# A change to a kernel

A Trainium2 kernel in raw Bass. Each change is traced through the code before it is run; then its result is given, and at the end why.

## The inputs

From the reference program:

~~~python
D_MODEL = 1024
BATCH = 1
SEQ = 128
DEPTH = 2
DEC_BATCH = 1
DEC_SEQ = 2048
PAST_LEN = 128
GRID_W = 64
D_MIX = D_MODEL
BRANCH_W = D_MIX // 4
Q_BLOCK = 128
ROPE_THETA = 10000.0
EPS = 1e-6
MLA_V = 64
MLA_HEADS = BRANCH_W // MLA_V
MLA_NOPE = 64
MLA_ROPE = 32
MLA_QK = MLA_NOPE + MLA_ROPE
MLA_Q_RANK = 192
MLA_KV_RANK = 128
MLA_W = MLA_HEADS * MLA_V
SSD_P = 64
SSD_HEADS = BRANCH_W // SSD_P
SSD_W = SSD_HEADS * SSD_P
SSD_GROUPS = 2
SSD_N = 64
SSD_CONV = 3
SSD_CHUNK = 128
SSD_CONV_CH = SSD_W + 2 * SSD_GROUPS * SSD_N
CF_W = BRANCH_W
CF_K = 31
GQA_HD = 64
GQA_HEADS = BRANCH_W // GQA_HD
GQA_KV_HEADS = 2
GQA_W = GQA_HEADS * GQA_HD
SPLITS = (MLA_Q_RANK, MLA_KV_RANK, MLA_ROPE, MLA_W,
          SSD_CONV_CH, 2 * SSD_HEADS, SSD_W,
          CF_W, CF_W, CF_W,
          GQA_W, GQA_KV_HEADS * GQA_HD, GQA_KV_HEADS * GQA_HD, GQA_W)
IN_W = sum(SPLITS)
kernel_name = 'hybrid_diffusion_mla_ssd_conformer_gqa'
~~~

The reference program's inputs, by name, type and shape:

~~~text
x_prompt: float32 [1, 128, 1024]
x_sample: float32 [1, 2048, 1024]
cache_mla_ckv: float32 [1, 2, 128, 128]
cache_mla_krope: float32 [1, 2, 128, 32]
cache_gqa_k: float32 [1, 2, 128, 2, 64]
cache_gqa_v: float32 [1, 2, 128, 2, 64]
state_ssd: float32 [1, 2, 2, 4, 64, 64]
c: float32 [1, 1024]
c_ctx: float32 [1024]
w_mod: float32 [2, 1024, 3072]
b_mod: float32 [2, 3072]
norm_g: float32 [2, 1024]
w_in: float32 [2, 1024, 2920]
w_out: float32 [2, 1024, 1024]
mla_q_norm_g: float32 [2, 192]
mla_w_uq: float32 [2, 192, 384]
mla_kv_norm_g: float32 [2, 128]
mla_w_ukv: float32 [2, 128, 512]
mla_q_head_g: float32 [2, 96]
mla_k_head_g: float32 [2, 96]
ssd_conv_w: float32 [2, 3, 512]
ssd_conv_b: float32 [2, 512]
ssd_dt_bias: float32 [2, 2, 4]
ssd_a_log: float32 [2, 2, 4]
ssd_d: float32 [2, 4]
ssd_norm_g: float32 [2, 256]
cf_conv_w: float32 [2, 31, 256]
cf_conv_b: float32 [2, 256]
cf_ln_g: float32 [2, 256]
cf_ln_b: float32 [2, 256]
gqa_q_g: float32 [2, 64]
gqa_k_g: float32 [2, 64]
~~~

## The kernel

This version passes the check below. Parts that the changes do not touch are left out, as marked.

~~~python
from contextlib import ExitStack
import numpy as np
import concourse.bass as bass
from concourse import mybir
F32 = mybir.dt.float32
F32R = mybir.dt.float32r
I32 = mybir.dt.int32
ALU = mybir.AluOpType
ACT = mybir.ActivationFunctionType
AX = mybir.AxisListType
P = 128
D = 1024
DC = D // P
DEPTH = 2
LAT = 2048
NLAT = LAT // P
# ... lines 17 to 20 left out
GRID_W = 64
# ... lines 22 to 28 left out
QR, KVR, ROPE, NOPE, QK, HD = 192, 128, 32, 64, 96, 64
NH = 8
KEYS = (NLAT + 1) * P
NMLA = 4
PART_LOADS = ((32, 80), (32, 16))
KW = 31
def rope_table():
    def tab(dim):
        quarter = dim // 4
        inv = np.float32(THETA) ** (-np.arange(quarter, dtype=np.float32) / np.float32(quarter))
        row = np.repeat(np.arange(LAT // GRID_W), GRID_W).astype(np.float32)
# ... lines 40 to 50 left out
START = 1
# ... lines 52 to 75 left out
def emit(ins, sem, eng, value):
    ins.then_inc(sem, 1)
    eng.wait_ge(sem, value + START)
# ... lines 79 to 110 left out
class Scope:
    def __init__(self, nc, x, tag, banks=None):
        self.nc, self.x, self.tag, self.sems, self.banks = nc, x, tag, [], banks and banks.take()
    def sb(self, name, shape, dt=F32):
        return self.x.enter_context(self.nc.sbuf_tensor(f"{self.tag}_{name}", shape, dt))
    def ps(self, name, shape):
        return self.x.enter_context(self.nc.psum_tensor(f"{self.tag}_{name}", shape, F32))
# ... lines 118 to 132 left out
def constants(pool, K, M):
# ... lines 134 to 138 left out
    K.banks.set_up(pool, named=True)
    pool.sem_inc(M.ready, 1)
    step(pool.memset(K.ident2[:, :], 0.0))
    for base in (0, -HD):
        step(pool.affine_select(out=K.ident2[:, :], in_=K.ident2[:, :], compare_op=ALU.not_equal,
                                fill=1.0, base=base, pattern=[[-1, HD]], channel_multiplier=1))
# ... lines 145 to 148 left out
    K.banks.set_up(pool, named=False)
# ... lines 150 to 158 left out
        self.made, self.ready, self.zeroed, self.cond, self.tanhed, self.silued = (
            s.sem(n) for n in ("made", "ready", "zeroed", "cond", "tanhed", "silued"))
        self.w_loaded = [s.sem(f"w_loaded{i}") for i in range(4)]
        self.small, self.small_turned, self.used, self.rowed, self.turned, self.kept, self.steps, self.edged = (
            s.sem(n) for n in ("small", "small_turned", "used", "rowed", "turned", "kept", "steps", "edged"))
# ... lines 164 to 166 left out
        for (p0, p1), w in zip(QUAD, rows):
# ... lines 168 to 173 left out
GROUP = 2 * P
NGRP = LAT // GROUP
XC_CTX, YC_CTX = LAT + 1, LAT + KW // 2
# ... lines 177 to 179 left out
def load_weight_rows(sp, A, l, parts, c, raw, loaded):
    at = 0
# ... lines 182 to 184 left out
class InputWeights:
# ... lines 186 to 194 left out
    def add_parts(self, second):
        self.turned = [self.s.sb(f"turned{i}", [P, 2, DC, P], F32R) for i in range(2)]
        self.fw, self.fb = self.s.sb("fw", [P, 2, KW]), self.s.sb("fb", [P, 2])
        self.hi, self.lo = [self.s.sb("hi0", [P, DC, D], F32R)], [self.s.sb("lo0", [P, DC, D], F32R)]
        with self.s.nc.sbuf_tensor(f"{self.s.tag}_mod", [P, DC, 2 * D], F32) as mod:
# ... lines 200 to 212 left out
        self.X = s.sb("X", [P, 4, NT * P + 2])
# ... lines 214 to 217 left out
class OutputAhead:
    def __init__(self, nc, x, l, spare):
        s = Scope(nc, x, f"ahead{l}")
        with nc.sbuf_tensor(f"ahead{l}_mod", [P, DC, 2 * D], F32) as mod:
# ... lines 222 to 234 left out
def channels_phase(nc, A, K, S, l, xin, W, M):
    hi, lo, hi_next, lo_next = W.hi[0], W.lo[0], W.hi[1], W.lo[1]
    with ExitStack() as x:
# ... lines 238 to 242 left out
        XB = [s.sb(f"XB{i}", [P, 4, 2 + GROUP]) for i in range(2)]
        XY, XH = (W.raw[i][:, :].rearrange("p (f t) -> p f t", f=4) for i in (2, 3))
# ... lines 245 to 262 left out
        def evac_from(m, c):
            at = slice(c % 4 * P, (c % 4 + 1) * P)
# ... lines 265 to 272 left out
        def _(sp):
# ... lines 274 to 352 left out
            for g in range(NGRP + 1):
# ... lines 354 to 361 left out
                at = g * GROUP if g < NGRP else YC_CTX
# ... lines 363 to 455 left out
        def _(act):
# ... lines 457 to 493 left out
            def evac_x(g, j):
                n = len(subs(g)) * P
                at = 2 if g < NGRP else 3
# ... lines 497 to 574 left out
        def _(dve):
# ... lines 576 to 579 left out
            def rms_scale(m):
# ... lines 581 to 584 left out
                def newton(ins):
# ... lines 586 to 588 left out
                    else:
                        ins.then_inc(q["r_ready"], 1)
# ... lines 591 to 603 left out
            def conv_x(g):
                X, w_ = XB[g % 2], width(g)
# ... lines 606 to 615 left out
                for k in (0, 2):
                    for f in range(4):
# ... lines 618 to 620 left out
                        ins = dve.scalar_tensor_tensor(XY[:, f, 0:w_], X[:, f, k:k + w_], cw[:, f, k:k + 1], XY[:, f, 0:w_],
                                                       ALU.mult, ALU.add)
                        if final:
                            ins.then_inc(q["xy_ready"], 1)
# ... lines 625 to 634 left out
            def modulate():
# ... lines 636 to 641 left out
                dve.wait_ge(M.turned, 1 + START)
                for j in range(4):
                    at = slice(4 * j, 4 * j + 4)
# ... lines 645 to 647 left out
                ins = dve.tensor_tensor(K.mod[:, 0, :, 0:DC], K.mod[:, 0, :, 0:DC], M.ng[:, 0, :].unsqueeze(1).broadcast_to([P, 2, DC]), ALU.mult)
# ... lines 649 to 653 left out
            if first:
# ... lines 655 to 665 left out
                for m in range(2):
                    dve.wait_ge(q["turned"], m + 1 + START)
# ... lines 668 to 710 left out
def gates_phase(nc, A, K, S, l, W):
# ... lines 712 to 714 left out
    WIN = ALL // 2 + ALL % 2
    with ExitStack() as x:
# ... lines 717 to 728 left out
        loads = lambda n: h_loads(l, n)
# ... lines 730 to 766 left out
        def _(pe):
            for n in range(NT):
                pe.wait_ge(ht_loaded[n % 2], 16 * loads(n))
# ... lines 770 to 792 left out
        def _(dve):
# ... lines 794 to 796 left out
            def tap(i, k):
# ... lines 798 to 800 left out
                for f in range(2):
# ... lines 802 to 808 left out
                    ins = dve.scalar_tensor_tensor(y, win[i][:, f, k:k + WIN], fw[:, f, k:k + 1], y, ALU.mult, ALU.add)
                    if final:
                        ins.then_inc(q["conv_ready"], 1)
# ... lines 812 to 833 left out
def heads_phase(nc, A, K, S, l, W):
    hi, lo = W.hi[0], W.lo[0]
    NE = A_G + NDT
    with ExitStack() as x:
# ... lines 838 to 876 left out
        loads = lambda n: h_loads(l, NT + n)
        block = s.block()
        @block.sync
        def _(sp):
# ... lines 881 to 892 left out
            def load_piece(i):
                a, b = PIECES[i]
                sp.dma_start(early.X[:, :, a:b], S.XC[:, :, a:b].rearrange("f p t -> p f t")).then_inc(K.x_early[i], 16)
# ... lines 896 to 905 left out
            for n in range(NT + 2):
# ... lines 907 to 924 left out
                if n >= 2:
# ... lines 926 to 934 left out
                    for o in range(2):
                        part = slice(o * HD, (o + 1) * HD)
                        sp.dma_start(S.QG[o, :, :, :, tok].rearrange("k s r t -> r (k s) t"),
                                     GST[part, 0:2, :, :].rearrange("r k s t -> r (k s) t").bitcast(F32)).then_inc(q["g_stored"], 16)
                        sp.dma_start(S.KG[o, :, :, key].rearrange("s r t -> r s t"),
                                     GST[part, 2, :, :].bitcast(F32)).then_inc(q["g_stored"], 16)
# ... lines 941 to 961 left out
        def _(pe):
# ... lines 963 to 969 left out
            for n in range(NT + 2):
                if n < NT:
                    pe.wait_ge(ht_loaded[n % 2], 16 * loads(n))
# ... lines 973 to 994 left out
                if n < NT:
# ... lines 996 to 1001 left out
                    pe.transpose(bL[:, 2 * P:3 * P], ck[:, :], K.ident[:, :]).then_inc(q["s1_done"], 1)
        @block.scalar
        def _(act):
            def square(out, src, n, total):
                return act.activation(out, src, ACT.Square, scale=float(n) ** -0.5, accum_out=total)
            for n in range(NT + 2):
# ... lines 1008 to 1024 left out
                if n >= 2:
                    act.wait_ge(q["s3_done"], n - 1 + START)
                    act.wait_ge(q["q_stored"], 16 * (n - 2) + START)
                    act.activation(QST[:, 0, :, :], bQ[0:QK, :], ACT.Copy).then_inc(q["qst_ready"], 1)
                    act.wait_ge(q["k_stored"], 16 * (n - 2) + START)
                    act.activation(KST[:, 0, :, :], bR[0:QK, :], ACT.Copy).then_inc(q["kst_ready"], 1)
                    act.wait_ge(q["s5_done"], n - 1 + START)
                    act.wait_ge(q["g_stored"], 64 * (n - 2) + START)
                    act.activation(GST[:, :, 0, :], bG[:, 0:3 * P].rearrange("p (k t) -> p k t", k=3), ACT.Copy).then_inc(q["gst_ready"], 1)
                if n < NT:
# ... lines 1035 to 1042 left out
                    act.activation(LT[:, 2, :], bL[:, 2 * P:3 * P], ACT.Copy).then_inc(q["lt_ready"], 1)
        @block.vector
        def _(dve):
# ... lines 1046 to 1073 left out
            def heads(m):
                def rows(a, b_, w_):
# ... lines 1076 to 1124 left out
    before = [g for g in range(h % 2, h + 1, 2)]
    return l * 2 * (first + rest) + sum(first if g < NMLA else rest for g in before)
def scan_phase(nc, A, K, S, l, F, spare, early):
# ... lines 1128 to 1130 left out
    NR = 3
    BACK = [CTX] + list(range(NLAT - 1, -1, -1))
    FWD = [CTX] + list(range(NLAT))
    with ExitStack() as x:
        s = Scope(nc, x, f"scan{l}", K.banks)
        n8 = [P, NT, 8]
        XT = s.sb("XT", [P, NT, 3 * P])
# ... lines 1138 to 1142 left out
        R = [t[:, :].rearrange("p (a h t) -> p a h t", a=2, h=4) for t in spare[0:NR]]
# ... lines 1144 to 1160 left out
        X, dt, bias, al, dsk, si = early.X, early.dt, early.bias, early.al, early.dsk, early.si
# ... lines 1162 to 1175 left out
        def piece(n):
            at = conv_at(n, 1)
# ... lines 1178 to 1182 left out
        def diagonal(ap, h):
            rows = slice(h // 2 * HD, h // 2 * HD + HD)
# ... lines 1185 to 1219 left out
        def _(pool):
            zero = Chain(pool, q["zeroed"])
# ... lines 1222 to 1224 left out
            pool.dma_start(F.Q1[0:QK, :], S.QM[0, 0, :, 0:LAT]).then_inc(K.qk_loaded[0][0], 16)
            K.banks.set_back(pool)
            pool.wait_ge(q["c_stored"], 80 + START)
            pool.dma_start(F.K1[0:QK, :], S.KM[0, 0, :, 0:KEYS]).then_inc(K.qk_loaded[0][0], 16)
            pool.wait_ge(K.qk_loaded[0][0], head_loads(l, 0, 0))
        @block.tensor
        def _(pe):
            def turn(i):
# ... lines 1233 to 1236 left out
                at = i % 2 * 512
                for f in range(3):
                    mm = pe.transpose(pS[:, at + f * P:at + (f + 1) * P], X[:, f, cols(n)], K.ident[:, :])
                mm.then_inc(q["turned"], 1)
# ... lines 1241 to 1246 left out
            def scores(k):
# ... lines 1248 to 1251 left out
                for grp in range(2):
                    rows = slice(grp * HD, (grp + 1) * HD)
# ... lines 1254 to 1265 left out
            def made(k):
# ... lines 1267 to 1271 left out
            def carried(k):
# ... lines 1273 to 1276 left out
                pe.matmul(pO[:, W4:2 * W4], X[:, 3, cols(n)], SB[:, n, :], start=True, stop=True).then_inc(q["off_done"], 1)
            def products(k):
# ... lines 1279 to 1281 left out
                for h in range(4):
                    at = slice(h * HD, (h + 1) * HD)
# ... lines 1284 to 1336 left out
        def _(act):
# ... lines 1338 to 1342 left out
            def copy(i):
                act.wait_ge(q["turned"], i + 1 + START)
                act.activation(XT[:, BACK[i], :], pS[:, i % 2 * 512:i % 2 * 512 + 3 * P], ACT.Copy).then_inc(q["xt_ready"], 1)
            def skip(i):
                act.wait_ge(q["xt_ready"], i + 1 + START)
                for h in range(4):
                    at = slice(h * HD, (h + 1) * HD)
                    ins = act.activation(xd[:, BACK[i], at], XT[:, BACK[i], at], ACT.Copy, scale=dsk[:, h:h + 1])
                ins.then_inc(q["xd_ready"], 1)
            def rows(k):
                if k >= NR:
                    act.wait_ge(q["seg_done"], k - NR + 1 + START)
                for dr, tri in ((0, UPTO), (1, FROM)):
                    for h in range(4):
                        at = 4 * dr + h
                        ins = act.activation(R[k % NR][:, dr, h, :], K.tri[:, tri, :], ACT.Copy, scale=dA[:, FWD[k], at:at + 1])
                ins.then_inc(q["R_ready"], 1)
            def steps(k):
# ... lines 1361 to 1363 left out
                for dr in range(2):
                    for h in range(4):
                        ins = act.activation(xdt[k % 2][:, dr, h, :], XT[:, n, h * HD:(h + 1) * HD], ACT.Copy,
                                             scale=dt[:, n, 4 * dr + h:4 * dr + h + 1])
                ins.then_inc(q["xdt_ready"], 1)
# ... lines 1369 to 1373 left out
            for i in range(NT):
# ... lines 1375 to 1378 left out
                if i == 3:
                    act.wait_ge(q["c_turned"], 1 + START)
                    act.activation(c["ckT"][:, :], pt, ACT.Copy).then_inc(q["c_copied"], 1)
# ... lines 1382 to 1391 left out
                elif i == 12:
                    act.wait_ge(q["c_kt_done"], 1 + START)
                    act.activation(KST[:, 0, :, :], pk, ACT.Copy)
                    act.activation(GST[:, :, 0, :], pgk.rearrange("p (o t) -> p o t", o=2), ACT.Copy).then_inc(q["c_st_ready"], 1)
# ... lines 1396 to 1398 left out
            for i in range(4):
                ins = act.activation(fin[:, i, :], pG[:, i * P + i % 2 * HD:i * P + i % 2 * HD + HD], ACT.Copy)
            ins.then_inc(q["fin_ready"], 1)
# ... lines 1402 to 1412 left out
        def _(dve):
# ... lines 1414 to 1443 left out
            def update(new, old, decay, made_, done):
                for h in range(4):
                    ins = dve.scalar_tensor_tensor(diagonal(new, h), diagonal(old, h), decay[h // 2 * HD:h // 2 * HD + HD, h:h + 1],
                                                   diagonal(made_, h), ALU.mult, ALU.add)
                    if h == 3:
                        ins.then_inc(done, 1)
            def first_state(new, made_, done):
                for grp in range(2):
                    rows, at = slice(grp * HD, (grp + 1) * HD), slice(2 * grp * HD, (2 * grp + 2) * HD)
                    ins = dve.tensor_copy(new[rows, at], made_[rows, at])
                ins.then_inc(done, 1)
# ... lines 1455 to 1474 left out
            for i in range(NLAT):
# ... lines 1476 to 1487 left out
                elif i == 12:
# ... lines 1489 to 1506 left out
            for k in range(NT):
# ... lines 1508 to 1535 left out
                emit(dve.tensor_tensor(y[:, :], pY[:, 0:W4], rest, ALU.add), q["y_read"], dve, k + 1)
# ... lines 1537 to 1540 left out
def attention_phase(nc, A, K, S, l, F, O, spare, M):
    NKT = NLAT + 1
    QB = 1024
    NSB = NH * LAT // QB
    PER = LAT // QB
    WIDE = LAT // 1024
    NT_Q = QB // P
    DVE_ADDS = list(range(1, NKT))
    NADD = len(DVE_ADDS)
    NPB = 5
    RM = QK + 1
    def is_mla(h):
        return h < NMLA
    with ExitStack() as x:
# ... lines 1555 to 1557 left out
        K2 = [s.sb(f"K2{i}", [P, KEYS], F32R) for i in range(2)]
        Q2 = [s.sb(f"Q2{i}", [P, LAT], F32R) for i in range(2)]
        V = [s.sb(f"V{i}", [P, NKT, HD]) for i in range(2)]
        Pb = [s.sb(f"Pb{i}", [P, QB]) for i in range(NPB)]
# ... lines 1562 to 1570 stand in the diff
        cmx = s.sb("cmx", [P, NH])
        csum = s.sb("csum", [P, NH])
        cP = s.sb("cP", [P, NH, P])
        cPT, cO = cP, cV
        p1 = s.ps("p1", [P, QB])
        ST = [s.ps(f"ST{i}", [P, QB]) for i in range(2)]
# ... lines 1577 to 1583 stand in the diff
            names += "bias_loaded m_used grown_ready m_row_ready g_stored m_stored m_loaded".split()
        q = {n: s.sem(n) for n in names}
        block = s.block()
        grow, mrow = (cP[:, 4 * i:4 * i + 4, :].rearrange("p h t -> p (h t)") for i in range(2))
        def loads(h, part):
            return head_loads(l, h, part)
        @block.sync
        def _(sp):
            def load_v(h):
                if h >= 2:
                    sp.wait_ge(q["pv_done"], (h - 1) * PER * NKT + START)
                sp.dma_start(V[h % 2][:, :, :], S.V[h, :, 0:NKT, :]).then_inc(q[f"v_loaded{h % 2}"], 16)
# ... lines 1596 to 1604 left out
            for part in range(2):
                sp.dma_start(cQ[part][0:QK, 0:NMLA, :], S.QM[part, :, :, ctx_q].rearrange("h r t -> r h t")).then_inc(q["c_loaded"], 16)
                sp.dma_start(cK[part][0:QK, 0:NMLA, :], S.KM[part, :, :, ctx_k].rearrange("h r t -> r h t")).then_inc(q["c_loaded"], 16)
                for h in range(NMLA, NH):
                    o, pair = h % 2, (h - NMLA) // 2
                    sp.dma_start(cQ[part][0:HD, h, :], S.QG[o, pair, part, :, ctx_q]).then_inc(q["c_loaded"], 16)
                    sp.dma_start(cK[part][0:HD, h, :], S.KG[pair, part, :, ctx_k]).then_inc(q["c_loaded"], 16)
# ... lines 1612 to 1615 left out
            if modulate:
                for c in range(DC):
                    load_mod(c)
                for j, (p0, p1) in enumerate(QUAD):
                    at = 2 * D + j % 2 * 512
                    sp.dma_start(grow[p0:p1, :], A["b_mod"][j // 2, at:at + 512].partition_broadcast(2)).then_inc(q["bias_loaded"], 16)
                    sp.dma_start(mrow[p0:p1, :], A["b_mod"][1, j * 512:(j + 1) * 512].partition_broadcast(2)).then_inc(q["bias_loaded"], 16)
# ... lines 1623 to 1625 left out
                for j, (p0, p1) in enumerate(QUAD):
                    sp.dma_start(S.MROW[:, j * 512:(j + 1) * 512], mrow[p0:p1, :]).then_inc(q["m_stored"], 16)
                sp.wait_ge(q["m_stored"], 64 + START)
                with nc.allow_non_contiguous_dma(reason="channels on partitions"):
                    for k in range(2):
                        for part in range(2):
                            sp.dma_start(K.mod[:, 1, k, (1 - part) * DC:(2 - part) * DC],
                                         S.MROW[k, part * D:(part + 1) * D].rearrange("(c p) -> p c", p=P)).then_inc(q["m_loaded"], 16)
                sp.wait_ge(q["grown_ready"], 4 + START)
                for j, (p0, p1) in enumerate(QUAD):
                    sp.dma_start(S.GROW[j // 2, :, j % 2 * 512:j % 2 * 512 + 512], grow[p0:p1, :]).then_inc(q["g_stored"], 16)
# ... lines 1637 to 1648 left out
            def load_ahead_o():
                sp.wait_ge(q["stored0"], 32 * NSB // 2 + START)
                sp.wait_ge(q["stored1"], 32 * (NSB // 2 - 1) + START)
                for n in range(2):
                    sp.dma_start(O.O[n], S.O[n * P:(n + 1) * P, :]).then_inc(q["ahead_loaded"], 16)
            for B in range(NSB):
                h, b = divmod(B, PER)
                if B == NSB - 2:
                    load_ahead()
                if B == NSB - 1:
                    load_ahead_o()
                sp.wait_ge(q["o_ready"], 8 * B + 4 + START)
                for half in range(2):
                    if half:
                        sp.wait_ge(q["o_ready"], 8 * B + 8 + START)
                    rows = slice(b * QB + half * 512, b * QB + half * 512 + 512)
                    sp.dma_start(S.O[rows, h * HD:(h + 1) * HD].rearrange("(t p) d -> p t d", p=P),
                                 Ost[B % 2][:, :, half * HD:(half + 1) * HD]).then_inc(q[f"stored{B % 2}"], 16)
                if b == PER - 1 and h + 2 < NH:
# ... lines 1668 to 1673 left out
            for i in range(2):
                sp.wait_ge(q[f"stored{i}"], 32 * NSB // 2 + START)
# ... lines 1676 to 1680 left out
        def _(pool):
            def load(h):
                par, (a, b) = h % 2, K.qk_loaded[h % 2]
                if is_mla(h):
# ... lines 1685 to 1690 left out
                else:
                    o, pair = h % 2, (h - NMLA) // 2
# ... lines 1693 to 1696 left out
                    pool.dma_start(Q1[par][0:HD, :], qhi[:, toks]).then_inc(a, 16)
                    pool.dma_start(Q2[par][HD:P, :], qhi[:, toks]).then_inc(a, 16)
                    pool.dma_start(Q1[par][HD:P, :], qlo[:, toks]).then_inc(a, 16)
# ... lines 1700 to 1706 stand in the diff
            K.banks.set_back(pool)
            pool.wait_ge(q["c_loaded"], 16 * 20 + START)
            for t_ in (cQ, cK):
                for rows, hs in ((slice(0, QK), slice(0, NMLA)), (slice(0, HD), slice(NMLA, NH))):
                    summed(pool.tensor_tensor(t_[0][rows, hs, :], t_[0][rows, hs, :], t_[1][rows, hs, :], ALU.add))
            for h in range(2, NH):
                pool.wait_ge(q["st_done"], (h - 1) * PER * NKT + START)
                if h in (NMLA, NMLA + 1):
                    zero(pool.memset(K2[h % 2][0:HD, :].bitcast(F32), 0.0))
                    pool.memset(K2[h % 2][0:1, :].bitcast(F32), 1.0).then_inc(q["ones_set"], 1)
                load(h)
        @block.tensor
        def _(pe):
            def fill(B, r):
                h, b = divmod(B, PER)
                par = h % 2
                if B == 0:
                    out = (p1, ST[1])[r % 2]
                    if r >= 2:
                        pe.wait_ge(q["red_done"], r - 1 + START)
                else:
                    out = p1
                    pe.wait_ge(q["red_done"], B * NKT + r + START)
                if r == 0:
                    for i in range(NT_Q):
                        t = i // 2 + i % 2 * (NT_Q // 2)
                        q0 = b * QB + t * P
                        if is_mla(h):
                            qt, kt = Q1[par][0:QK, q0:q0 + P], K1[par][0:QK, LAT:KEYS]
                        elif t < NT_Q // 2:
                            qt, kt = Q1[par][0:HD, q0:q0 + P], K1[par][0:HD, LAT:KEYS]
                        else:
                            qt, kt = Q2[par][HD:P, q0:q0 + P], K1[par][HD:P, LAT:KEYS]
                        mm = pe.matmul(out[:, t * P:(t + 1) * P], qt, kt, start=True, stop=True)
                else:
                    t, w = divmod(r - 1, WIDE)
                    q0 = b * QB + t * P
                    for c in range(2):
                        k0 = w * 1024 + c * 512
                        if is_mla(h):
                            qt, kt = Q1[par][0:QK, q0:q0 + P], K1[par][0:QK, k0:k0 + 512]
                        elif c == 0:
                            qt, kt = Q1[par][0:HD, q0:q0 + P], K1[par][0:HD, k0:k0 + 512]
                        else:
                            qt, kt = Q2[par][HD:P, q0:q0 + P], K1[par][HD:P, k0:k0 + 512]
                        mm = pe.matmul(out[:, c * 512:(c + 1) * 512], qt, kt, start=True, stop=True)
                mm.then_inc(q["p1_done"], 1)
            def context_scores():
                pe.wait_ge(q["c_summed"], 4 + START)
                for h in range(NH):
                    rows = slice(0, QK if is_mla(h) else HD)
                    mm = pe.matmul(p1[:, h * P:(h + 1) * P], cQ[0][rows, h, :], cK[0][rows, h, :], start=True, stop=True)
                mm.then_inc(q["c_s_done"], 1)
            def context_turn():
                pe.wait_ge(q["c_e_ready"], NH + START)
                for h in range(NH):
                    mm = pe.transpose(p1[:, h * P:(h + 1) * P], cP[:, h, :], K.ident[:, :])
                mm.then_inc(q["c_t_done"], 1)
            def context_values():
                pe.wait_ge(q["c_t_ready"], 1 + START)
                pe.wait_ge(q["c_v_loaded"], 16 + START)
# ... lines 1768 to 1779 stand in the diff
                else:
                    pe.wait_ge(q["acc_done"], (B + 1) * NADD + START)
                    if B:
                        pe.wait_ge(q["o_ready"], 8 * B + START)
                for t in range(4):
                    at = slice((4 * half + t) * P, (4 * half + t + 1) * P)
                    mm = pe.transpose(misc[:, t * P:(t + 1) * P], acc[B % 2][:, at], K.ident[:, :])
                mm.then_inc(q["den_turned"], 1)
            def turn_last_sums():
                pe.wait_ge(q["acc_done"], NSB * NADD + START)
                for t in range(NT_Q):
                    mm = pe.transpose(ST[0][:, t * P:(t + 1) * P], acc[(NSB - 1) % 2][:, t * P:(t + 1) * P], K.ident[:, :])
                mm.then_inc(q["den_turned"], 1)
            def turn(B):
                pe.wait_ge(q["rden_ready"], B + 1 + START)
                pe.wait_ge(q["ot_copied"], B + 1 + START)
                for t in range(4):
                    mm = pe.transpose(misc[:, t * P:(t + 1) * P], OTs[:, t * P:(t + 1) * P], K.ident[:, :])
                mm.then_inc(q["turned"], 1)
            def scores(B, kt):
                h, b = divmod(B, PER)
                par, unit = h % 2, B * NKT + kt
                ks = slice(kt * P, (kt + 1) * P)
                outs = [ST[unit % 2][:, half * 512:(half + 1) * 512] for half in range(2)]
                qs = [slice(b * QB + half * 512, b * QB + half * 512 + 512) for half in range(2)]
                if is_mla(h):
                    for half in range(2):
                        pe.matmul(outs[half], K1[par][0:QK, ks], Q2[par][0:QK, qs[half]], start=True, stop=False)
                    for half in range(2):
                        pe.matmul(outs[half], K1[par][0:RM, ks], Q1[par][0:RM, qs[half]], start=False, stop=False)
# ... lines 1810 to 1817 left out
            def pv(B, kt):
                par, unit = B // PER % 2, B * NKT + kt
                pe.wait_ge(q["exp_done"], unit + 1 + START)
                if kt == 0 and B:
                    pe.wait_ge(q["ot_copied"], B + START)
                for o in range(2):
                    mm = pe.matmul(OT[o * HD:(o + 1) * HD, :], V[par][:, kt, :], Pb[unit % NPB][:, o * 512:(o + 1) * 512],
                                   start=(kt == 0), stop=(kt == NKT - 1))
                mm.then_inc(q["pv_done"], 1)
            def product(k):
                c = k % DC
                pe.wait_ge(M.w_loaded[c // 2], (64 if k < DC else 128) + START)
                if k == DC:
                    pe.wait_ge(q["o_ready"], 8 + START)
                M.product(pe, misc, c, [O.mod[:, c, 512 * j:512 * (j + 1)] for j in range(4)]).then_inc(q["m_used"], 1)
# ... lines 1833 to 1855 stand in the diff
                        scores(B, v)
                    if last and u == 4:
                        context_scores()
                    elif last and u == 12:
                        context_turn()
                    elif last and u == 16:
# ... lines 1862 to 1865 left out
                    elif modulate and B == 1 and u >= 14:
                        for c in range(4):
                            product(DC + 2 * (u - 14) + c)
                    if u == 2 and B:
                        if modulate and B == 1:
                            pe.wait_ge(q["m_row_ready"], 4 + START)
                        elif modulate and B == 2:
                            pe.wait_ge(q["grown_ready"], 4 + START)
                        turn_sums(B - 1, 0)
                    if u == 4 and B:
                        turn_sums(B - 1, 1)
# ... lines 1877 to 1891 stand in the diff
            turn(NSB - 1)
        @block.scalar
# ... lines 1894 to 1902 stand in the diff
                    act.wait_ge(q["g_stored"], 64 + START)
                    act.wait_ge(q["m_stored"], 64 + START)
                for h in hs:
                    act.activation(cP[:, h, :], p1[:, h * P:(h + 1) * P], ACT.Exp, bias=cmx[:, h:h + 1],
                                   accum_out=csum[:, h:h + 1]).then_inc(q["c_e_ready"], 1)
            def context_copy():
                act.wait_ge(q["c_t_done"], 1 + START)
                act.activation(cPT[:, :, :], p1[:, :], ACT.Copy).then_inc(q["c_t_ready"], 1)
            def copy_ot(B):
                act.wait_ge(q["pv_done"], (B + 1) * NKT + START)
                if B:
                    act.wait_ge(q["turned"], B + START)
                act.activation(OTs[:, :], OT[:, :], ACT.Copy).then_inc(q["ot_copied"], 1)
            def output(B, half):
                act.wait_ge(q["turned"], B + 1 + START)
                if B >= 2:
                    act.wait_ge(q[f"stored{B % 2}"], 32 * (B // 2) + START)
                for t in range(4):
                    at = t * P + half * HD
                    act.activation(Ost[B % 2][:, t, half * HD:(half + 1) * HD], misc[:, at:at + HD], ACT.Copy,
                                   scale=rden[:, half * 4 + t:half * 4 + t + 1]).then_inc(q["o_ready"], 1)
            def high(c):
                if modulate and c == 0:
                    act.wait_ge(q["m_used"], 2 * DC + START)
                act.wait_ge(q[f"w_loaded{c % 2}"], 16 * (c // 2 + 1) + START)
                act.activation(O.hi[:, c, :], O.raw[c % 2][:, :], ACT.Copy).then_inc(q["w_high"], 1)
            row(0)
            for B in range(NSB):
# ... lines 1931 to 1936 stand in the diff
                        act.wait_ge(q["pv_done"], unit - NPB + 1 + START)
                        act.wait_ge(q["acc_done"], was[0] * NADD + DVE_ADDS.index(max(was[1], 1)) + 1 + START)
                    act.activation(Pb[unit % NPB][:, :], ST[unit % 2][:, :], ACT.Exp).then_inc(q["exp_done"], 1)
# ... lines 1940 to 1943 left out
                    if 2 <= B < 2 + DC // 2 and u in (4, 7):
                        high(2 * (B - 2) + u // 7)
                    if B == NSB - 1 and 7 <= u <= 10:
# ... lines 1947 to 1954 stand in the diff
        @block.vector
        def _(dve):
            def reduce(B, r):
# ... lines 1958 to 1974 stand in the diff
                                  ALU.add).then_inc(q["den_summed"], 1)
            def sum_last_keys():
                dve.wait_ge(q["den_turned"], 2 * NSB - 1 + START)
                dve.tensor_reduce(dsum[:, :], ST[0][:, :].rearrange("p (t k) -> p t k", k=P), AX.X,
                                  ALU.add).then_inc(q["den_summed"], 1)
            def inverse(B):
                dve.wait_ge(q["den_summed"], 2 * B + (1 if B == NSB - 1 else 2) + START)
                if B:
                    dve.wait_ge(q["o_ready"], 8 * B + START)
                dve.reciprocal(rden[:, :], dsum[:, :]).then_inc(q["rden_ready"], 1)
            def context_maxima():
                dve.wait_ge(q["c_s_done"], 1 + START)
                dve.tensor_reduce(cmx[:, :], p1[:, :].rearrange("p (h k) -> p h k", k=P), AX.X, ALU.max,
                                  negate=True).then_inc(q["c_mx_ready"], 1)
            def context_output():
                dve.wait_ge(q["c_e_ready"], NH + START)
                emit(dve.reciprocal(csum[:, :], csum[:, :]), q["c_r_ready"], dve, 1)
                dve.wait_ge(q["c_pv_done"], 1 + START)
                dve.tensor_tensor(cO[:, :, :], p1[:, 0:NH * HD].rearrange("p (h d) -> p h d", d=HD),
                                  csum[:, :].unsqueeze(2).broadcast_to([P, NH, HD]), ALU.mult).then_inc(q["c_o_ready"], 1)
            def add(B, u):
# ... lines 1996 to 1998 left out
                unit = B * NKT + u
                prob = Pb[unit % NPB]
                dve.wait_ge(q["exp_done"], unit + 1 + START)
                if u == 1:
                    if B >= 2:
                        dve.wait_ge(q["den_turned"], 2 * B - 2 + START)
                    ins = dve.tensor_tensor(sums[:, :], Pb[(unit - 1) % NPB][:, :], prob[:, :], ALU.add)
                else:
                    ins = dve.tensor_tensor(sums[:, :], sums[:, :], prob[:, :], ALU.add)
                ins.then_inc(q["acc_done"], 1)
# ... lines 2009 to 2015 left out
            def add_bias(row, ready):
                for p0, p1 in QUAD:
                    dve.tensor_tensor(row[p0:p1, :], misc[p0:p1, :], row[p0:p1, :], ALU.add).then_inc(q[ready], 1)
# ... lines 2019 to 2024 stand in the diff
                    dve.wait_ge(q["bias_loaded"], 128 + START)
                    dve.wait_ge(q["m_used"], DC + START)
                    add_bias(mrow, "m_row_ready")
                elif modulate and B == 2:
                    dve.wait_ge(q["m_used"], 2 * DC + START)
                    add_bias(grow, "grown_ready")
                elif modulate and B == 3:
                    dve.wait_ge(q["m_loaded"], 64 + START)
# ... lines 2033 to 2042 stand in the diff
                        context_maxima()
                    if u in (3, 5) and B:
                        sum_keys(B - 1, u // 5)
                    if u == 5 and B:
# ... lines 2047 to 2049 left out
                    if B == NSB - 1 and u == 16:
                        halve_gains()
                add(B, NKT - 1)
            sum_last_keys()
            inverse(NSB - 1)
            context_output()
def output_phase(nc, A, K, S, l, xin, xout, ahead, W):
    with ExitStack() as x:
# ... lines 2058 to 2071 left out
        X = [s.sb(f"X{i}", [P, D]) for i in range(2)]
# ... lines 2073 to 2097 left out
        def _(sp):
            def load(n, par):
                rows = bass.ds(n * P, P)
                sp.dma_start(C[par][:, :, :], S.YC[:, :, bass.ds(YC_CTX if is_ctx(n) else n * P, P)].rearrange("f p t -> p f t")).then_inc(loaded[par], 16)
                sp.dma_start(O[par][:, :], S.O[rows, :]).then_inc(loaded[par], 16)
                sp.dma_start(G[par][:, :], S.G[rows, :]).then_inc(loaded[par], 16)
            def load_x(n, par):
                sp.dma_start(X[par][:, :], xin[bass.ds(n * P, P), :]).then_inc(x_loaded[par], 16)
# ... lines 2106 to 2135 left out
        def _(pe):
            def turn_conv(n, par, cnt):
                pe.wait_ge(loaded[par], cnt * 48 + START)
                pe.wait_ge(lo_ready, (0 if isinstance(n, int) and n < 2 else n - 1) + START)
                for f in range(2):
                    mm = pe.transpose(pT[par][:, f * P:(f + 1) * P], inputs(n, par)[1][:, f, :], K.ident[:, :])
# ... lines 2142 to 2174 left out
        def _(act):
# ... lines 2176 to 2183 left out
            def body(n, par, j, more, ahead):
# ... lines 2185 to 2188 left out
                act.activation(oTh[par][:, :, :], pT[par][:, :], ACT.Copy).then_inc(ot_ready, 1)
# ... lines 2190 to 2292 left out
class Persistent:
    def __init__(self, nc, x):
        def sb(name, shape):
            return x.enter_context(nc.sbuf_tensor(name, shape, F32))
        self.ident = sb("ident", [P, P])
# ... lines 2298 to 2310 left out
        self.qk_loaded = [[x.enter_context(nc.semaphore(f"qk_loaded{i}{part}")) for part in "ab"] for i in range(2)]
# ... lines 2312 to 2314 left out
        K = Persistent(nc, x)
# ... lines 2316 to 2354 left out
~~~

## The check

Each version is built for the chip and then run in the instruction-level simulator with its race detector on. The run must end, and the outputs must be finite and agree with the reference within bounds. A version can fail by a data race, a semaphore race, a deadlock, NaN or inf, wrong values, a read of memory that it has not written, or a refusal by the build. The simulator fills memory that was never written with NaN and refuses most reads of bytes that still belong to an earlier tile.

## Change 1, to the kernel above

~~~diff
--- before.py
+++ after.py
@@ -1562,9 +1562,8 @@
         acc = [s.sb(f"acc{i}", [P, QB]) for i in range(2)]
         OTs = s.sb("OTs", [P, 512])
         dsum, rden = (s.sb(n, [P, NT_Q]) for n in ("dsum", "rden"))
-        mx = s.sb("mx", [P, NT_Q, WIDE + 1])
-        mtm = s.sb("mtm", [P, NT_Q, QK + 1])
-        mtg = s.sb("mtg", [P, NT_Q, 1])
+        mx = [s.sb(f"mx{i}", [P, NT_Q, WIDE + 1]) for i in range(2)]
+        mneg, mturn = s.sb("mneg", [P, 32], F32R), s.sb("mturn", [P, 32], F32R)
         Ost = [s.sb(f"Ost{i}", [P, 4, 2 * HD]) for i in range(2)]
         cQ, cK = ([r[:, :].rearrange("r (h t) -> r h t", t=P) for r in spare[2 * i:2 * i + 2]] for i in range(2))
         cV = s.sb("cV", [P, NH, HD])
@@ -1577,7 +1576,7 @@
         OT = s.ps("OT", [P, 512])
         misc = s.ps("misc", [P, 512])
         names = ("v_loaded0 v_loaded1 zeroed ones ones_set st_done exp_done pv_done acc_done "
-                 "p1_done red_done negm_ready mrow_done mrow_ready ot_copied den_turned den_summed rden_ready turned o_ready "
+                 "p1_done red_done negm_ready mrow_turned mrow_ready0 mrow_ready1 ot_copied den_turned den_summed rden_ready turned o_ready "
                  "stored0 stored1 c_loaded c_v_loaded c_summed c_s_done c_mx_ready c_e_ready c_t_done c_t_ready c_pv_done c_r_ready c_o_ready c_stored w_loaded0 w_loaded1 w_high w_low gains halved ahead_loaded").split()
         modulate = l == 0
         if modulate:
@@ -1700,7 +1699,7 @@
                     pool.dma_start(K2[par][HD:P, :], klo[:, keys]).then_inc(b, 16)
             zero, summed, ones = Chain(pool, q["zeroed"]), Chain(pool, q["c_summed"]), Chain(pool, q["ones"])
             load(0)
-            zero(pool.memset(mtm[:, :, :], 0.0))
+            zero(pool.memset(mneg[:, :].bitcast(F32), 0.0))
             for i in range(2):
                 ones(pool.memset(K1[i][QK:RM, :].bitcast(F32), 1.0))
             load(1)
@@ -1768,12 +1767,6 @@
                 for h in range(NH):
                     mm = pe.matmul(p1[:, h * HD:(h + 1) * HD], cPT[:, h, :], cV[:, h, :], start=True, stop=True)
                 mm.then_inc(q["c_pv_done"], 1)
-            def max_row(B):
-                mt, rows = (mtm, QK + 1) if is_mla(B // PER) else (mtg, 1)
-                pe.wait_ge(q["negm_ready"], B + 1 + START)
-                for t in range(NT_Q):
-                    mm = pe.transpose(p1[0:rows, t * P:(t + 1) * P], mt[:, t, :], K.ident[:, :])
-                mm.then_inc(q["mrow_done"], 1)
             def turn_sums(B, half):
                 if half:
                     pe.wait_ge(q["den_summed"], 2 * B + 1 + START)
@@ -1833,23 +1826,25 @@
             pe.wait_ge(K.qk_loaded[0][0], loads(0, 0))
             for r in range(NKT):
                 fill(0, r)
-            max_row(0)
+            fill(1, 0)
             pe.wait_ge(K.qk_loaded[0][1], loads(0, 1))
             pe.wait_ge(q["ones"], 2 + START)
             for B in range(NSB):
                 h, b = divmod(B, PER)
                 last = B == NSB - 1
-                pe.wait_ge(q["mrow_ready"], B + 1 + START)
+                pe.wait_ge(q[f"mrow_ready{B % 2}"], 16 * (B // 2 + 1) + START)
                 if b == 0:
                     pe.wait_ge(q[f"v_loaded{h % 2}"], 16 * (h // 2 + 1) + START)
-                if b == PER - 1 and not last:
-                    for part in range(2):
-                        pe.wait_ge(K.qk_loaded[(h + 1) % 2][part], loads(h + 1, part))
-                    if h + 1 in (NMLA, NMLA + 1):
-                        pe.wait_ge(q["ones_set"], h + 2 - NMLA + START)
                 for u in range(0, NKT, 2):
-                    if not last:
-                        fill(B + 1, u)
+                    if u < NKT - 1 and not last:
+                        fill(B + 1, u + 1)
+                    elif u == NKT - 1 and B + 2 < NSB:
+                        if b == 0:
+                            for part in range(2):
+                                pe.wait_ge(K.qk_loaded[(h + 1) % 2][part], loads(h + 1, part))
+                            if h + 1 in (NMLA, NMLA + 1):
+                                pe.wait_ge(q["ones_set"], h + 2 - NMLA + START)
+                        fill(B + 2, 0)
                     for v in range(u, min(u + 2, NKT)):
                         if B * NKT + v >= 2:
                             pe.wait_ge(q["exp_done"], B * NKT + v - 1 + START)
@@ -1877,15 +1872,13 @@
                     if u == 6 and B:
                         turn(B - 1)
                     if u < NKT - 1 and not last:
-                        fill(B + 1, u + 1)
+                        fill(B + 1, u + 2)
                     if u == 0 and B:
                         pv(B - 1, NKT - 1)
                     elif 0 < u < NKT - 1:
                         pv(B, u - 2)
                         pv(B, u - 1)
                 pv(B, NKT - 3)
-                if not last:
-                    max_row(B + 1)
                 pv(B, NKT - 2)
             pv(NSB - 1, NKT - 1)
             turn_last_sums()
@@ -1894,9 +1887,10 @@
         def _(act):
             def row(B):
                 h, b = divmod(B, PER)
-                act.wait_ge(q["mrow_done"], B + 1 + START)
+                act.wait_ge(q["mrow_turned"], B + 1 + START)
                 at, to = (QK, Q1) if is_mla(h) else (0, Q2)
-                act.activation(to[h % 2][at:at + 1, b * QB:(b + 1) * QB], p1[at:at + 1, :], ACT.Copy).then_inc(q["mrow_ready"], 1)
+                act.dma_start(to[h % 2][at:at + 1, b * QB:(b + 1) * QB].rearrange("r (t i k) -> r i t k", i=4, k=32),
+                              mturn[:, :].rearrange("(i t) k -> i t k", i=4)[:, 0:NT_Q, :]).then_inc(q[f"mrow_ready{B % 2}"], 16)
             def context_exp(hs):
                 act.wait_ge(q["c_mx_ready"], 1 + START)
                 if modulate:
@@ -1931,6 +1925,8 @@
                 h, b = divmod(B, PER)
                 for u in range(NKT):
                     unit = B * NKT + u
+                    if u == NKT - 1 and B < NSB - 1:
+                        row(B + 1)
                     act.wait_ge(q["st_done"], unit + 1 + START)
                     if unit >= NPB:
                         was = divmod(unit - NPB, NKT)
@@ -1947,8 +1943,6 @@
                         context_exp((2 * u - 14, 2 * u - 13))
                     elif B == NSB - 1 and u == 14:
                         context_copy()
-                    if u == NKT - 1 and B < NSB - 1:
-                        row(B + 1)
             copy_ot(NSB - 1)
             for half in range(2):
                 output(NSB - 1, half)
@@ -1958,17 +1952,19 @@
                 dve.wait_ge(q["p1_done"], B * NKT + r + 1 + START)
                 made = ST[1] if B == 0 and r % 2 else p1
                 if r == 0:
-                    ins = dve.tensor_reduce(mx[:, :, WIDE], made[:, :].rearrange("p (t k) -> p t k", t=NT_Q), AX.X, ALU.max)
+                    ins = dve.tensor_reduce(mx[B % 2][:, :, WIDE], made[:, :].rearrange("p (t k) -> p t k", t=NT_Q), AX.X, ALU.max)
                 else:
                     t, w = divmod(r - 1, WIDE)
-                    ins = dve.tensor_reduce(mx[:, t, w:w + 1], made[:, :], AX.X, ALU.max)
+                    ins = dve.tensor_reduce(mx[B % 2][:, t, w:w + 1], made[:, :], AX.X, ALU.max)
                 ins.then_inc(q["red_done"], 1)
             def maxima(B):
                 dve.wait_ge(q["red_done"], (B + 1) * NKT + START)
-                out = mtm[:, :, QK:RM] if is_mla(B // PER) else mtg[:, :, :]
                 if B == 0:
                     dve.wait_ge(q["zeroed"], 1 + START)
-                dve.tensor_reduce(out, mx[:, :, :], AX.X, ALU.max, negate=True).then_inc(q["negm_ready"], 1)
+                else:
+                    dve.wait_ge(q[f"mrow_ready{(B - 1) % 2}"], 16 * ((B - 1) // 2 + 1) + START)
+                emit(dve.tensor_reduce(mneg[:, 0:NT_Q], mx[B % 2][:, :, :], AX.X, ALU.max, negate=True), q["negm_ready"], dve, B + 1)
+                dve.transpose(mturn[:, :], mneg[:, :]).then_inc(q["mrow_turned"], 1)
             def sum_keys(B, half):
                 dve.wait_ge(q["den_turned"], 2 * B + half + 1 + START)
                 dve.tensor_reduce(dsum[:, 4 * half:4 * half + 4], misc[:, :].rearrange("p (t k) -> p t k", k=P), AX.X,
@@ -2019,6 +2015,7 @@
             for r in range(NKT):
                 reduce(0, r)
             maxima(0)
+            reduce(1, 0)
             for B in range(NSB):
                 h, b = divmod(B, PER)
                 if modulate and B == 1:
@@ -2033,10 +2030,12 @@
                     dve.scalar_tensor_tensor(K.mod[:, 1, :, 0:DC], K.mod[:, 1, :, 0:DC], 1.0,
                                              M.ng[:, 1, :].unsqueeze(1).broadcast_to([P, 2, DC]), ALU.add, ALU.mult)
                 for u in range(NKT):
-                    if B < NSB - 1:
-                        reduce(B + 1, u)
-                        if u == NKT - 1:
+                    if u < NKT - 1 and B < NSB - 1:
+                        reduce(B + 1, u + 1)
+                        if u == NKT - 2:
                             maxima(B + 1)
+                    elif u == NKT - 1 and B + 2 < NSB:
+                        reduce(B + 2, 0)
                     if u - 1 in DVE_ADDS:
                         add(B, u - 1)
                     if B == NSB - 1 and u == 6:
~~~

### Trace

1. The diff, hunk by hunk.
 - Tiles: `mx` becomes two tiles; `mtm` and `mtg` go; `mneg` and `mturn`, both `[P, 32]` in `F32R`, arrive.
 - Names: `mrow_done` and `mrow_ready` go; `mrow_turned`, `mrow_ready0` and `mrow_ready1` arrive.
 - Pool: the first `zero(...)` now clears `mneg` through a float32 bitcast.
 - PE: `max_row` is removed; `fill(1, 0)` joins the prologue; fills move one position earlier, and `fill(B + 2, 0)` runs at u = 16; the load waits move there; the row wait is now in multiples of 16.
 - ACT: `row` becomes an `act.dma_start` from `mturn` into `Q1` or `Q2`, and it moves ahead of the u = 16 exponential.
 - DVE: `reduce` picks `mx[B % 2]`; `maxima` writes `mneg`, waits, then transposes into `mturn`; the loop's reduces move with the fills.

2. Fills against reduces: do the counts still meet?
 NKT = 17. The prologue fills units 0 to 16 for block 0, then `fill(1, 0)`, which waits `q["red_done"], B * NKT + r`, that is 17. Reduces 0 to 16 supply it.
 In block 0, u = 0 issues fill(1,1) and fill(1,2), u = 2 issues 3 and 4, and so on to u = 14 with 15 and 16. At u = 16, `fill(B + 2, 0)` waits 34.
 DVE runs `reduce(1, 0)` after `maxima(0)`, then `reduce(B + 1, u + 1)` for u = 0 to 15, then `reduce(B + 2, 0)`. Both orders are 17, 18, ..., 33, 34.
 At B = 14 the guard `B + 2 < NSB` is 16 < 16, so neither engine makes unit 16·17. At B = 15 nothing is filled. The sequences agree.

3. Could `reduce(B + 2, 0)` overwrite maxima still in use?
 It writes `mx[B % 2]`. The `maxima(B + 1)` just before it reads the other tile, and the last reader of `mx[B % 2]` was `maxima(B)`, a block earlier, whose `emit` made the DVE wait for that reduce on `negm_ready`. `maxima` itself opens with `dve.wait_ge(q["red_done"], (B + 1) * NKT + START)`, so its reads follow all 17 completed writes. The extra tile covers the early reduce.

4. Does `fill(B + 2, 0)` read queries and keys already loaded?
 At b = 0, B + 2 is block 0 of head h + 1, and the two `K.qk_loaded` waits stand directly before it, with `ones_set` for heads 4 and 5. At b = 1, B + 2 is block 1 of that same head, so the waits were met one block earlier.
 For head 2 the loader waits `(h - 1) * PER * NKT` = 34 score units. PE asks for head 2 at B = 2, after 34 units were issued in blocks 0 and 1, so there is no cycle.

5. Can the moved `row(B + 1)` deadlock ACT?
 It waits `mrow_turned` B + 2 before the exponential of u = 16. DVE issues `maxima(B + 1)` in its u = 15 iteration, ahead of `add(B, 14)`. Before that it needs fill(B+1,16), which PE issues at u = 14 after scores 14 and 15. Scores 15 need exponentials only through u = 13, and ACT has already issued those through u = 15. Nothing needed depends on the exponential of u = 16.

6. Are `mneg` and `mturn` safe to rewrite and fully written?
 For B = 0, `dve.wait_ge(q["zeroed"], 1 + START)` orders the memset, so columns 8 to 31 are zeros. For later B the wait is `16 * ((B - 1) // 2 + 1)` on the parity semaphore of the previous row: for B = 1, 16 on `mrow_ready0`; for B = 2, 16 on `mrow_ready1`; for B = 3, 32 on `mrow_ready0`. Each is the full count of the DMA that read `mturn`. The `emit` wait separates the reduce from the transpose that reads it. The K2 clears still follow one earlier increment of `zeroed`.

7. Is the transposed order right?
 A DVE transpose works in 32 × 32 blocks, so `mturn[32i + t, k]` holds `mneg[32i + k, t]`, the query t·128 + 32i + k. The destination view `"r (t i k) -> r i t k"` puts i, t, k at t·128 + i·32 + k. As flat indices these agree.

8. Can the DMA source be addressed that way?
 `mturn[:, :].rearrange("(i t) k -> i t k", i=4)[:, 0:NT_Q, :]` has dim 0 stepping 32 partitions and dim 1 stepping one whole partition, eight times.
 The Trainium skill's DMA page says an SBUF-side pattern whose non-leading dim steps partitions builds and mis-addresses, because the partition comes from dim 0 alone and later steps run on inside that partition's row. Read so, t = 1 to 7 would come from bytes past `mturn`'s 128-byte row, giving foreign or wrong negated maxima. Whether the simulator follows the chip here or reads the view flat is not stated. This is a fault on the chip, and a possible F, G or E in the check.

9. Is the DMA legal for its issuing queue at all?
 The instruction is `act.dma_start(to[h % 2][at:at + 1, ...]..., mturn[...]...)`. The source is `F32R`. For heads 4 to 7 the destination is Q2, printed as `s.sb(f"Q2{i}", [P, LAT], F32R)`. For the first heads it is Q1, whose declaration is left out.
 Does matching the dtypes avoid a cast? The DMA page answers no: a float32r source is read as float32, so a float32r destination always casts. Casting belongs to the GpSimd-issued path only, and the page says the restriction is enforced at build time. A DMA issued from ACT takes the hardware path.
 Nothing in the line escapes this: neither operand carries `.bitcast(F32)`. The printed code is consistent with the rule: `load` fills Q1 and Q2 through `pool.dma_start`, and stores of `GST` carry `.bitcast(F32)` on `sp`. In the old version the row was an ACT copy, a compute instruction, so no DMA rule applied to it.
 All 16 calls of `row` are emitted in Python while building, and those for B = 8 to 15 certainly have the printed F32R destination Q2. The refusal does not depend on a schedule.

10. One more shape question on that line: the destination view has dims 1, 4, 8, 32 and the source 4, 8, 32. Whether the builder accepts the extra unit dim is not stated on any printed line; if it does not, the outcome is also a refusal.

11. Removed blocks: `mrow_done` had one waiter, in `row`, now replaced by `mrow_turned`. The old single `mrow_ready` wait on PE becomes `16 * (B // 2 + 1)` on the parity semaphore, which rows 0, 2, 4 and 1, 3, 5 raise by 16 each. No waiter is orphaned.

12. Weighing. The rescheduling of fills, reduces, tiles and semaphores closes. Two faults stand on the new DMA. The float32r-to-float32r transfer on an ACT queue is a cast on a path that cannot cast, met while the kernel is built and certain on every schedule. The partition-stepping source would be met only afterwards, in the run. The forecast is that the build will refuse the kernel at the `act.dma_start` in `row`.

Verdict before the run: the build refuses it (chance of passing: 9 in 100).

### Result

The version was refused by the build.

~~~text
AssertionError: Cannot rearrange SBTensorHandle or PSumTensorHandle across different partitions
  line 2334, in build: attention_phase(nc, A, K, S, l, F, O, W.raw, M)
  line 1886, in attention_phase: @block.scalar
  line 1923, in _: row(0)
  line 1893, in row: mturn[:, :].rearrange("(i t) k -> i t k", i=4)[:, 0:NT_Q, :]).then_inc(q[f"mrow_ready{B % 2}"], 16)
~~~

## Trying a fix

Step 8 found this view: the assertion refuses `mturn[:, :].rearrange("(i t) k -> i t k", i=4)`, reached from `row(0)`, before the DMA exists. Each partition needs its own slice, counted as 16 * 4 * NT_Q = 512; step 9's cast needs `.bitcast(F32)` on both operands.

~~~diff
--- before.py
+++ after.py
@@ -1833,5 +1833,5 @@
                 h, b = divmod(B, PER)
                 last = B == NSB - 1
-                pe.wait_ge(q[f"mrow_ready{B % 2}"], 16 * (B // 2 + 1) + START)
+                pe.wait_ge(q[f"mrow_ready{B % 2}"], 64 * NT_Q * (B // 2 + 1) + START)
                 if b == 0:
                     pe.wait_ge(q[f"v_loaded{h % 2}"], 16 * (h // 2 + 1) + START)
@@ -1890,6 +1890,9 @@
                 act.wait_ge(q["mrow_turned"], B + 1 + START)
                 at, to = (QK, Q1) if is_mla(h) else (0, Q2)
-                act.dma_start(to[h % 2][at:at + 1, b * QB:(b + 1) * QB].rearrange("r (t i k) -> r i t k", i=4, k=32),
-                              mturn[:, :].rearrange("(i t) k -> i t k", i=4)[:, 0:NT_Q, :]).then_inc(q[f"mrow_ready{B % 2}"], 16)
+                for i in range(4):
+                    for t in range(NT_Q):
+                        c0 = b * QB + t * P + i * 32
+                        act.dma_start(to[h % 2][at:at + 1, c0:c0 + 32].bitcast(F32),
+                                      mturn[i * 32 + t:i * 32 + t + 1, :].bitcast(F32)).then_inc(q[f"mrow_ready{B % 2}"], 16)
             def context_exp(hs):
                 act.wait_ge(q["c_mx_ready"], 1 + START)
@@ -1963,5 +1966,5 @@
                     dve.wait_ge(q["zeroed"], 1 + START)
                 else:
-                    dve.wait_ge(q[f"mrow_ready{(B - 1) % 2}"], 16 * ((B - 1) // 2 + 1) + START)
+                    dve.wait_ge(q[f"mrow_ready{(B - 1) % 2}"], 64 * NT_Q * ((B - 1) // 2 + 1) + START)
                 emit(dve.tensor_reduce(mneg[:, 0:NT_Q], mx[B % 2][:, :, :], AX.X, ALU.max, negate=True), q["negm_ready"], dve, B + 1)
                 dve.transpose(mturn[:, :], mneg[:, :]).then_inc(q["mrow_turned"], 1)
~~~

Every transfer now has shape [1, 32] on both sides, no partition dimension is rearranged, and float32 meets float32. The 32 slices cover all 1024 columns once, and both waiters ask for 512 per row, 4096 on each semaphore after eight rows. The remaining risks are that count, a build rule on float32 writes into a float32r matmul operand, and the float32r transpose on DVE, which the first refusal hid. A pass is somewhat likelier than not. Chance of passing: 60 in 100.

The patched version was refused by the build.

~~~text
DOES NOT COMPILE: (StreamTranspose: I-16867)Source Kernel "kernel:"File "kernel.py",line 1970 [INTERNAL_ERROR] [NCC_IXCG864] ISA check failed
 6# 0x000055710FCFF59B in bin/walrus_driver
[cut]
~~~

### A second try, on top of the first

The first fault is gone: the views are built, and a second fault that it hid now shows. Code generation refuses a `StreamTranspose` at line 1970 with `ISA check failed`; the trace below is cut. `maxima` begins at line 1960 of the failing version and its transpose stands at 1967; the first patch added three lines in `row`, giving 1970. So the line is `dve.transpose(mturn[:, :], mneg[:, :])`, set off by the change. Both tiles are `[P, 32]`, whole 32 × 32 blocks, so the shape is regular, and the likely objection is their `F32R` type. A repair has to present 4-byte float32 elements. Bitcasting both operands does so, while the reduce still writes `mneg` as `F32R`, so its rounding is kept. No other printed DVE transpose exists.

~~~diff
--- before.py
+++ after.py
@@ -1968,5 +1968,5 @@
                     dve.wait_ge(q[f"mrow_ready{(B - 1) % 2}"], 64 * NT_Q * ((B - 1) // 2 + 1) + START)
                 emit(dve.tensor_reduce(mneg[:, 0:NT_Q], mx[B % 2][:, :, :], AX.X, ALU.max, negate=True), q["negm_ready"], dve, B + 1)
-                dve.transpose(mturn[:, :], mneg[:, :]).then_inc(q["mrow_turned"], 1)
+                dve.transpose(mturn[:, :].bitcast(F32), mneg[:, :].bitcast(F32)).then_inc(q["mrow_turned"], 1)
             def sum_keys(B, half):
                 dve.wait_ge(q["den_turned"], 2 * B + half + 1 + START)
~~~

The transpose now moves plain float32 elements of whole 32 × 32 blocks, and the DMAs already read `mturn` as float32, so the bytes reach Q1 and Q2 as `mneg` held them. Order, counts and space stay as they were. What remains untested is the run: the semaphore count of 4096, the race detector's view of 32 transfers per row, and the moved fills. The trace and the recount find no fault there, so a pass is likelier than not. Chance of passing: 76 in 100.

The patched version passed the check.

The run confirms the second cause: bitcasting the transpose's operands was the only new edit, and the version passed; the patched version was not run on a chip. The patch cures both faults and keeps the new row path, but gives up the single DMA per row for 32. "Each partition needs its own slice" is false: only the partition rearrange is refused, and the kernel stores `mrow[p0:p1, :]` directly. The DMA bitcasts were not tested alone.

## Why change 1 failed

Two rules decide this version. The first comes from the assertion: in raw Bass, `rearrange` may not split or regroup the partition dimension of an `SBTensorHandle` or `PSumTensorHandle`. The DMA page takes the partition from dim 0 alone, and `rearrange` stops such a view before `act.dma_start` is entered, so that call's dtypes and shapes were not examined.

The second comes from the two later runs: code generation refuses the Vector engine's transpose on `F32R` operands and accepts the same bytes as float32. Only the bitcast differs between those runs.

Before the change neither rule applied. The maxima were turned by `pe.transpose` from `mtm` or `mtg`, and ACT copied the row from `p1` with a compute instruction on plain slices.

On a chip. The build refuses this version, so no program exists and nothing reaches a chip.

The trace in hindsight. The forecast of a refusal at the `act.dma_start` in `row` was right, but its deciding step 9 rested on the float32r cast. `act.dma_start` was never entered; whether it would be refused for that was not run, since the patched version adds `.bitcast(F32)` to both operands.

Step 8 singled out the guilty expression but took from the page that it "builds and mis-addresses"; `rearrange` refuses it.

Step 12 is false in "would be met only afterwards, in the run": it is met first, while building. Step 9's "All 16 calls of `row` are emitted" is false too: the build stopped inside `row(0)`.

Step 12's "Two faults stand on the new DMA" leaves out a fault beside it. Step 7 settled the order that the DVE transpose gives and did not ask whether it may take `F32R` operands; the first try's run showed that it may not.

On step 10: the destination view was built without error, and the patched version uses `[1, 32]` on both sides. The counts in steps 2 to 6 hold on recount; step 9 left Q1's declaration open as unseen.

To carry over. When a change in raw Bass gives a DMA a view of an SBUF tile made with `rearrange`, check whether the pattern splits the tile's partition dimension: the builder refuses that while building, before it looks at the DMA's dtypes. Separate DMAs over plain partition slices avoid it, and the waits must then count every DMA. Check the dtype of each new compute instruction as well: the DVE transpose was refused on `F32R` and accepted through a float32 bitcast.
